# A change to a kernel

A Trainium2 kernel in raw Bass. Each change is traced through the code before it is run; then its result is given, and at the end why.

## The inputs

From the reference program:

~~~python
D_MODEL = 1024
BATCH = 1
SEQ = 512
DEPTH = 1
HEAD_DIM = 64
NSA_HEADS = 8
NSA_KV_GROUPS = 2
NSA_HPG = NSA_HEADS // NSA_KV_GROUPS
CMP_BLOCK = 32
CMP_STRIDE = 16
CMP_HIDDEN = 256
SEL_BLOCK = 64
SEL_TOPK = 16
NSA_WINDOW = 512
Q_BLOCK = 128
FORCE_SCORE = 1e6
DIL_GROUPS = ((128, 1), (512, 4), (2048, 16))
DIL_HPG = 4
DIL_HEADS = DIL_HPG * len(DIL_GROUPS)
DIL_BLOCK = 128
D_FF = -(-8 * D_MODEL // (3 * 256)) * 256
NSA_Q = NSA_HEADS * HEAD_DIM
NSA_KV = 3 * 2 * NSA_KV_GROUPS * HEAD_DIM
NSA_GATE = NSA_HEADS * 3
DIL_QKV = 3 * DIL_HEADS * HEAD_DIM
MERGE_GATE = 2 * D_MODEL
IN_SPLITS = tuple(int(c) for c in np.cumsum([NSA_Q, NSA_KV, NSA_GATE, DIL_QKV]))
D_IN = NSA_Q + NSA_KV + NSA_GATE + DIL_QKV + MERGE_GATE
NSA_OUT = NSA_HEADS * HEAD_DIM
DIL_OUT = DIL_HPG * HEAD_DIM
N_ALIBI = NSA_HEADS + DIL_HEADS
EPS = 1e-6
NEG_INF = -1e30
TINY = 1e-30
kernel_name = "hybrid_nsa_dilated_alibi_trunk"
_drawn_inputs = setup_inputs
def setup_inputs(seed: int = 0) -> dict:
    key = jax.random.key(seed)
    ks = jax.random.split(key, 16)
    def nrm(k, shape, fan):
        return jax.random.normal(k, shape, jnp.float32) * (fan ** -0.5)
    def gain(k, shape):
        return 1.0 + 0.01 * jax.random.normal(k, shape, jnp.float32)
    return {
        "x": jax.random.normal(ks[0], (BATCH, SEQ, D_MODEL), jnp.float32),
        "norm_mix": gain(ks[1], (DEPTH, D_MODEL)),
        "w_in": nrm(ks[2], (DEPTH, D_MODEL, D_IN), D_MODEL),
        "pe_k": 0.1 * jax.random.normal(ks[3], (DEPTH, CMP_BLOCK, HEAD_DIM), jnp.float32),
        "pe_v": 0.1 * jax.random.normal(ks[4], (DEPTH, CMP_BLOCK, HEAD_DIM), jnp.float32),
        "w_ck1": nrm(ks[5], (DEPTH, CMP_BLOCK * HEAD_DIM, CMP_HIDDEN), CMP_BLOCK * HEAD_DIM),
        "w_ck2": nrm(ks[6], (DEPTH, CMP_HIDDEN, HEAD_DIM), CMP_HIDDEN),
        "w_cv1": nrm(ks[7], (DEPTH, CMP_BLOCK * HEAD_DIM, CMP_HIDDEN), CMP_BLOCK * HEAD_DIM),
        "w_cv2": nrm(ks[8], (DEPTH, CMP_HIDDEN, HEAD_DIM), CMP_HIDDEN),
        "w_up_nsa": nrm(ks[9], (DEPTH, NSA_OUT, D_MODEL), NSA_OUT),
        "w_up_dil": nrm(ks[10], (DEPTH, DIL_OUT, D_MODEL), DIL_OUT),
        "w_out": nrm(ks[11], (DEPTH, D_MODEL, D_MODEL), D_MODEL),
        "norm_ffn": gain(ks[12], (DEPTH, D_MODEL)),
        "w_ffn_in": nrm(ks[13], (DEPTH, D_MODEL, 2 * D_FF), D_MODEL),
        "w_ffn_out": nrm(ks[14], (DEPTH, D_FF, D_MODEL), D_FF),
        "norm_final": gain(ks[15], (D_MODEL,)),
    }
def setup_inputs(seed=0):
    import zlib
    import numpy as np
    out = dict(_drawn_inputs(seed))
    spreads = {}
    factors = {'norm_mix': 8.0, 'pe_k': 8.0, 'pe_v': 10.514, 'norm_ffn': 33.077, 'norm_final': 32.717}
    for name, (base, spread) in spreads.items():
        noise = np.random.default_rng([zlib.crc32(name.encode()), seed]).standard_normal(out[name].shape)
        drawn = base * np.exp(spread * noise) if base else spread * noise
        out[name] = __import__('jax').numpy.asarray(drawn.astype(out[name].dtype))
    for name, factor in factors.items():
        out[name] = (out[name] * factor).astype(out[name].dtype)
    return out
~~~

## The kernel

This version passes the check below. Parts that the changes do not touch are left out, as marked.

~~~python
from contextlib import ExitStack
import concourse.bass as bass
from concourse import mybir
F32 = mybir.dt.float32
F32R = mybir.dt.float32r
I32 = mybir.dt.int32
ALU = mybir.AluOpType
ACT = mybir.ActivationFunctionType
AX = mybir.AxisListType
P = 128
D = 1024
S = 512
KC = D // P
TT = S // P
HD = 64
# ... lines 16 to 18 left out
FF = 2816
FT = FF // P
CMP = 32
PP = 16
CH = 256
EPS = 1e-6
NEG = -1e30
TINY = 1e-30
QSCALE = HD ** -0.5
# ... lines 28 to 32 left out
VA_N = 280
U_CMP, U_QB, U_KB, U_VB, U_QA, U_KA, U_VA, U_GM, U_UP, U_WO, U_IN, U_OUT = 0, 1, 4, 7, 10, 12, 13, 14, 22, 26, 30, 52
N_UNITS = U_OUT + FT // 2
SLOT = KC * VA_N
# ... lines 37 to 42 left out
DIL_STEPS = [(0, (1, 2)), (0, (3, 0)), (1, (0, 1, 2, 3)), (2, (0, 1, 2, 3))]
# ... lines 44 to 49 left out
def schedule():
# ... lines 51 to 89 left out
    halves = [(n, 4 * h) for n in tile for h in range(2)]
    ended = []
    def parts(count):
        for _ in range(count):
# ... lines 94 to 118 left out
TILE_BANK = {}
# ... lines 120 to 140 left out
def trunk(nc, x, norm_mix, w_in, pe_k, pe_v, w_ck1, w_ck2, w_cv1, w_cv2, w_up_nsa, w_up_dil,
          w_out, norm_ffn, w_ffn_in, w_ffn_out, norm_final, out, scratch):
    with ExitStack() as ctx:
        def sem(name):
            return ctx.enter_context(nc.semaphore(name))
        def at(name, shape, offset, dt=F32):
            return nc.alloc_sbuf_tensor_at(name, [P, *shape], dt, offset=offset)
        A = BASE
        E = A + 32768
        Fo = E + 26624
        B = Fo + 10240
        C = B + 6 * 4 * SLOT
        Dd = C + 16384
        G = Dd + 36864
        H = G + 4 * 4400
        nhi, nlo = (at(f"n_{k}", [KC, S], A + o, F32R) for k, o in (("hi", 0), ("lo", 16384)))
        raw = [at(f"w_raw{i}", [SLOT], B + 4 * SLOT * i) for i in range(2)]
        whi = [at(f"w_hi{i}", [SLOT], B + 4 * SLOT * (2 + i), F32R) for i in range(2)]
        wlo = [at(f"w_lo{i}", [SLOT], B + 4 * SLOT * (4 + i), F32R) for i in range(2)]
# ... lines 160 to 178 left out
        pt = at("probs_t", [2, 2, 512], Fo)
# ... lines 180 to 198 left out
        st = at("st", [4, 8], G + 15936)
# ... lines 200 to 203 left out
        de = at("de", [NG, TT, 2], G + 16640)
        dz = at("dz", [NG, TT, 2], G + 16736)
        dw = at("dw", [NG, TT, 2], G + 16832)
        dwl = at("dwl", [2, TT, 2], G + 16928)
        rrow = at("rrow", [S], H + 12288)
        rdiag = at("r_diag", [TT, P], H + 8192)
        ones = at("ones", [P], G + 17024)
        rhalf = at("rhalf", [2, TT], H + 14368)
        ctmp = at("cmp_tmp", [2, S], Fo)
        ya = at("ya", [4, S], H)
        yb = at("yb", [2, S], H + 8192)
# ... lines 215 to 217 left out
        x2 = at("x2", [TT, D], C)
        hhi, hlo = (at(f"h_{k}", [KC, S], Dd + o, F32R) for k, o in (("hi", 0), ("lo", 16384)))
        mt = at("merge_tmp", [2, 3, S], Fo - 2048)
        actt = at("act_t", [FT, S], A)
        ahi, alo = (at(f"a_{k}", [2, 2, S], A + 45056 + o, F32R) for k, o in (("hi", 0), ("lo", 8192)))
# ... lines 223 to 228 stand in the diff
        ps = [ctx.enter_context(nc.psum_tensor(f"bank{i}", [P, 512], F32)) for i in range(8)]
        x_in = [sem(f"x_in{i}") for i in range(TT)]
        rows_in, w2_in, gfin_in, x2_in = sem("rows_in"), sem("w2_in"), sem("gfin_in"), sem("x2_in")
        wck_in = [sem("wck_k_in"), sem("wck_v_in")]
        raw_full = [sem("raw_full0"), sem("raw_full1")]
        hi_done, lo_done, w_used = sem("hi_done"), sem("lo_done"), sem("w_used")
        pool_step, consts_ready = sem("pool_step"), sem("consts_ready")
        dve_step = sem("dve_step")
        rows_turned, cvec_ready = sem("rows_turned"), sem("cvec_ready")
        ss_ready, n_turned, n_hi, n_lo = (sem(k) for k in ("ss_ready", "n_turned", "n_hi", "n_lo"))
        first_raw, first_hi, first_lo = (sem(k) for k in ("first_raw", "first_hi", "first_lo"))
        r_ready, rdiag_ready, r_spread, rrow_ready, ones_ready = (
            sem(k) for k in ("r_ready", "rdiag_ready", "r_spread", "rrow_ready", "ones_ready"))
        cmp_tile_evac, rhalf_ready = sem("cmp_tile_evac"), sem("rhalf_ready")
        tile_ready, tile_evac_act, tile_evac_dve = (sem(k) for k in ("tile_ready", "tile_evac_act", "tile_evac_dve"))
        gm_tanh = sem("gm_tanh")
        cmp_tile_ready, blk_zeroed, blk_same, blk_cross, h_ready, h_tanh, h_rows_ready, h_spun, hs_ready = (
            sem(k) for k in ("cmp_tile_ready", "blk_zeroed", "blk_same", "blk_cross", "h_ready",
                              "h_tanh", "h_rows_ready", "h_spun", "hs_ready"))
        kv_ready, kv_evac = sem("kv_ready"), sem("kv_evac")
        v_rows_out = [sem("v_rows1_out"), sem("v_rows2_out")]
        v_rows_in = [sem("v_rows1_in"), sem("v_rows2_in")]
# ... lines 251 to 258 stand in the diff
        gate_tanh, gate_ready = sem("gate_tanh"), sem("gate_ready")
        s_ready, s_max, s_exp, p_ready, t_ready, t_evac, o_ready, y_evac = (
            sem(k) for k in ("s_ready", "s_max", "s_exp", "p_ready", "t_ready", "t_evac", "o_ready", "y_evac"))
        y_hi, y_lo = sem("y_hi"), sem("y_lo")
        ab_ready, m_sum, m_hi, m_lo = (sem(k) for k in ("ab_ready", "m_sum", "m_hi", "m_lo"))
        wo_ready, x2_sum, x2_ss, h_turned, h_hi, h_lo = (
            sem(k) for k in ("wo_ready", "x2_sum", "x2_ss", "h_turned", "h_hi", "h_lo"))
        gu_ready, g_scaled, gu_tanh, gt_mul, gu_free = (
            sem(k) for k in ("gu_ready", "g_scaled", "gu_tanh", "gt_mul", "gu_free"))
        a_hi, a_lo, fo_ready, x3_sum, x3_ss, fin_ready, out_done = (
            sem(k) for k in ("a_hi", "a_lo", "fo_ready", "x3_sum", "x3_ss", "fin_ready", "out_done"))
        xg_ready, r3_ready, last_ready, eps_ready, part_ready, root_ready = (
            sem(k) for k in ("xg_ready", "r3_ready", "last_ready", "eps_ready", "part_ready", "root_ready"))
        def slot_view(ring, u, k, n):
            return ring[u % 2][:, 0:k * n].rearrange("p (k n) -> p k n", k=k)
        def unit_used(u):
            if u == U_CMP:
                return cmp_tile_ready, 2
            if u < U_UP:
                return tile_ready, LAST_TILE[u] - 1
            if u < U_WO:
                return ab_ready, 2 * (u - U_UP) + 2
# ... lines 281 to 286 stand in the diff
            c, found = 0, []
            for b, i in NSA_STEPS[n % 5]:
                found.append((b, i, c, P * (i + 1)))
                c += P * (i + 1)
            return found
        v_rows = [nc.dram_tensor(f"v_rows{g}", (S, 256), F32, kind="Internal").ap() for g in (1, 2)]
        def blk_part(eng, a, g, s):
            rows = slice(HD * s, HD * s + HD)
            src = ctmp[HD * g:HD * g + HD, a, :].rearrange("p (s q c) -> p s q c", s=2, q=8)[:, s]
            code = cvec[rows, 16 + PP * a:32 + PP * a].rearrange("p (b q) -> p b q", q=8)
            for b in range(2):
                ins = eng.tensor_tensor(
                    blk[a][rows, 8 * b:8 * b + 8, g, 0:31], src[:, :, b:b + 31],
                    code[:, b, :].unsqueeze(2).to_broadcast([HD, 8, 31]), ALU.add)
# ... lines 301 to 303 left out
        def _(sp_):
            w_in_v = w_in[0].rearrange("(k p) n -> p k n", p=P)
            def load(u):
                if u >= 2:
                    sp_.wait_ge(lo_done, u - 1)
# ... lines 309 to 325 left out
                elif u < U_WO:
                    cols = slice(256 * (u - U_UP), 256 * (u - U_UP) + 256)
# ... lines 328 to 389 left out
            def load_in(s, j, count):
                sp_.wait_ge(lo_done, count)
# ... lines 392 to 400 left out
            with sp_.Fori(0, FT // 4) as i:
                for s in range(2):
                    sp_.wait_ge(lo_done, i * 2 + (U_OUT + s - 1))
# ... lines 404 to 408 left out
            for t in range(TT - 1):
                sp_.wait_ge(fin_ready, t + 1)
                sp_.dma_start(out[0, P * t:P * t + P, :], xg[:, t, :]).then_inc(out_done, 16)
            sp_.wait_ge(last_ready, 1)
            sp_.dma_start(out[0, P * (TT - 1):S, 512:1024], xg[:, TT - 1, 512:1024]).then_inc(out_done, 16)
            sp_.wait_ge(out_done, 16 * (TT + 1))
        @block.gpsimd
        def _(pool):
            steps = [0]
            def link(ins):
                steps[0] += 1
                ins.then_inc(pool_step, 1)
                pool.wait_ge(pool_step, steps[0])
# ... lines 422 to 424 left out
            pool.iota(dist[:], [[-1, S]], base=384, channel_multiplier=1).then_inc(consts_ready, 1)
# ... lines 426 to 435 left out
            pool.wait_ge(n_turned, KC)
# ... lines 437 to 447 left out
            pool.wait_ge(vc_zeroed, 1)
            for r in range(4):
                rows = slice(CMP * r, CMP * r + CMP)
                pool.tensor_copy(vcst[rows, r, :, :], vc[rows, :, :]).then_inc(vc_ready, 1)
            for f in range(KC):
# ... lines 453 to 463 stand in the diff
                act.wait_ge(raw_full[u % 2], raw_count(u))
                if u >= 2:
                    act.wait_ge(*unit_used(u - 2))
                n = unit_parts(u)[1]
                act.copy(whi[u % 2][:, 0:n], raw[u % 2][:, 0:n]).then_inc(hi_done, 1)
# ... lines 469 to 474 left out
            act.copy(whi[0][:, 0:1024], raw[0][:, 0:1024]).then_inc(first_hi, 1)
            for t in range(TT):
# ... lines 477 to 479 left out
                act.activation(xsq[:, t % 2, :], xs[:, t, :], ACT.Square,
                               accum_out=st[:, 0, t:t + 1]).then_inc(ss_ready, 1)
            act.wait_ge(cvec_ready, 1)
            def turned_hi(k):
                act.wait_ge(n_turned, k + 1)
                act.activation(nhi[:, k, :], ps[k % 4][:], ACT.Copy, scale=cvec[:, k:k + 1]).then_inc(n_hi, 1)
# ... lines 486 to 488 left out
            act.copy(whi[0][:, 1024:2048], raw[0][:, 1024:2048]).then_inc(hi_done, 1)
            for k in range(5, KC):
                turned_hi(k)
            def tile(n):
# ... lines 493 to 500 left out
                elif by_act(n):
# ... lines 502 to 504 left out
                    if u == U_VA:
                        act.activation(gate[:, a, :], b[:, 256:VA_N], ACT.Tanh, scale=rhalf[:, 0, a:a + 1]).then_inc(gate_tanh, 1)
# ... lines 507 to 509 left out
                    act.activation(dst, b[:, 0:256], ACT.Copy, scale=st[:, 3, a:a + 1]).then_inc(tile_evac_act, 1)
            def gate_of_merge(n):
                act.wait_ge(tile_evac_dve, evac_count(n))
                f = 2 * (TILES[n][0] - U_GM) + TILES[n][1]
                act.activation(gm[:, f, :], gm[:, f, :], ACT.Tanh, scale=0.5).then_inc(gm_tanh, 1)
            def cmp_hidden():
                act.wait_ge(h_ready, 1)
                act.activation(th[:], ps[2][:, 0:CH], ACT.Tanh, scale=0.5).then_inc(h_tanh, 1)
            def cmp_spin():
                act.wait_ge(h_spun, 1)
                act.copy(hs[:].rearrange("p m kv c -> p (m kv c)"), ps[3][:, 0:CH]).then_inc(hs_ready, 1)
            def nsa_exps(n):
                segments = nsa_segments(n)
                for r in range(2):
                    act.wait_ge(s_max, 2 * n + r + 1)
                    for k, (b, i, c, w) in enumerate(segments):
                        v = len(segments) * r + k
                        q = sp[n % 2][:, r, c:c + w]
                        ins = act.activation(q, q, ACT.Exp, scale=-1.0, bias=ust[:, n % 2, 0, v:v + 1],
                                             accum_out=ust[:, n % 2, 1, v:v + 1])
                ins.then_inc(s_exp, 1)
            def y_split_hi(part):
                if part == 0:
                    act.wait_ge(do_evac, 4)
                    act.wait_ge(t_ready, 2 * NSA_N)
                    act.copy(yhi[:, 4:6, :], yb[:]).then_inc(y_hi, 1)
                    act.wait_ge(y_evac, 3)
                    act.copy(yhi[:, 0:3, :], ya[:, 0:3, :]).then_inc(y_hi, 1)
                else:
                    act.wait_ge(y_evac, 4)
                    act.copy(yhi[:, 3, :], ya[:, 3, :]).then_inc(y_hi, 1)
            for job, n in SCHEDULE:
# ... lines 542 to 547 left out
                elif job == "dil_scores":
                    g, tiles = DIL_STEPS[n % 4]
                    for hh in range(2):
                        act.wait_ge(ds_max, 2 * n + hh + 1)
                        for i in tiles:
                            a, b = dil_cuts(g)[i]
                            ins = act.activation(dp[:, hh, a:b], dp[:, hh, a:b], ACT.Exp, scale=-1.0,
                                                 bias=dm[:, g, i, hh:hh + 1], accum_out=dm[:, g, i, 2 + hh:3 + hh])
                    ins.then_inc(ds_exp, 1)
                elif job == "dil_merge":
                    act.wait_ge(de_sub, n + 1)
                    act.activation(de[:], de[:], ACT.Exp).then_inc(de_exp, 1)
                elif job == "dil_turn":
                    act.wait_ge(dt_ready, 2 * n + 1)
# ... lines 562 to 568 stand in the diff
                elif job == "cmp_turn":
                    for g in range(2):
                        act.wait_ge(ct_ready, g + 1)
                        act.copy(pct[g][:], ps[g][:]).then_inc(pct_ready, 1)
                elif job == "part":
                    if n[1] == 0 and TILES[n[0]][1] == 0:
# ... lines 575 to 579 left out
                elif job == "turn":
                    if n == 0:
                        act.wait_ge(do_ready, 8)
                    elif n > 1:
                        act.wait_ge(o_ready, n - 1)
                    for r in range(2):
                        act.wait_ge(t_ready, 2 * n + r + 1)
                        act.copy(npt[:, n % 2, r, :], ps[4 + r][:]).then_inc(t_evac, 1)
# ... lines 588 to 591 left out
            for f in range(KC):
# ... lines 593 to 595 left out
                act.copy(mhi[:, f, :], mt[:, f % 2, 2, :]).then_inc(m_hi, 1)
            for u in range(U_WO + 1, U_IN + 1):
                split_hi(u)
            for t in range(TT):
# ... lines 600 to 605 left out
                for v in ((), (0,), (), (1, 2, 3))[t]:
# ... lines 607 to 609 left out
                    act.activation(sq[:], x2[:, v, :], ACT.Square, accum_out=st[:, 1, v:v + 1]).then_inc(x2_ss, 1)
            def ffn_in(i, s):
                o = 1 - s
                act.wait_ge(raw_full[o], i * 32 + (raw_count(U_IN + 1 + s)))
                act.wait_ge(gu_ready, i * 2 + (s + 1))
                act.copy(whi[o][:, 0:2048], raw[o][:, 0:2048]).then_inc(hi_done, 1)
            def tanh_gate(i, s):
                act.wait_ge(g_scaled, i * 2 + (s + 1))
                act.wait_ge(gt_mul, i * 2 + (s + 1))
                act.activation(tg[:, s, :], gs[:, s, :], ACT.Tanh, scale=0.5).then_inc(gu_tanh, 1)
            with act.Fori(0, FT // 2 - 1) as i:
                for s in range(2):
                    ffn_in(i, s)
                    tanh_gate(i, s)
            for s in range(2):
                ffn_in(FT // 2 - 1, s)
                if s:
                    act.copy(ahi[:, 0, :, :], actt[:, 0:2, :]).then_inc(a_hi, 1)
                tanh_gate(FT // 2 - 1, s)
            act.wait_ge(gu_free, 24)
            with act.Fori(0, FT // 4) as i:
                for s in range(2):
                    o = 1 - s
                    act.wait_ge(w_used, i * 2 + (s + 3))
# ... lines 634 to 650 stand in the diff
                act.wait_ge(r3_ready, t + 1)
# ... lines 652 to 667 stand in the diff
            act.dma_start(out[0, P * (TT - 1):S, 0:512], xg[:, TT - 1, 0:512]).then_inc(out_done, 16)
        @block.vector
        def _(dve):
            steps = [0]
            def link(ins):
                steps[0] += 1
                ins.then_inc(dve_step, 1)
                dve.wait_ge(dve_step, steps[0])
            def split_lo(u):
                dve.wait_ge(hi_done, u + 1)
                n = unit_parts(u)[1]
                dve.tensor_tensor(wlo[u % 2][:, 0:n], raw[u % 2][:, 0:n], whi[u % 2][:, 0:n].bitcast(F32),
                                  ALU.subtract).then_inc(lo_done, 1)
            def rsqrt(ss, v, y, t1, done=None):
                link(dve.tensor_scalar(v, ss, 1.0 / D, EPS, ALU.mult, ALU.add))
                link(dve.tensor_scalar(t1.bitcast(I32), v.bitcast(I32), 1, None, ALU.logical_shift_right))
                link(dve.tensor_scalar(y.bitcast(I32), t1.bitcast(I32), -1.0, float(0x5F3759DF), ALU.mult, ALU.add))
                for step in range(3):
                    link(dve.tensor_tensor(t1, y, y, ALU.mult))
                    link(dve.scalar_tensor_tensor(out=t1, in0=t1, scalar=-0.5, in1=v, op0=ALU.mult, op1=ALU.mult))
                    last = dve.scalar_tensor_tensor(out=y, in0=t1, scalar=1.5, in1=y, op0=ALU.add, op1=ALU.mult)
                    if done and step == 2:
                        last.then_inc(done[0], 1)
                        dve.wait_ge(*done)
# ... lines 692 to 697 left out
            def spread_r(norm, bank):
                dve.wait_ge(r_spread, norm + 1)
                dve.tensor_copy(rrow[:], ps[bank][:]).then_inc(rrow_ready, 1)
                dve.wait_ge(rrow_ready, norm + 1)
# ... lines 702 to 707 left out
            for k in range(KC):
# ... lines 709 to 711 left out
                if k == 4:
                    dve.wait_ge(hi_done, 1)
                    dve.tensor_tensor(wlo[0][:, 1024:2048], raw[0][:, 1024:2048], whi[0][:, 1024:2048].bitcast(F32),
                                      ALU.subtract).then_inc(lo_done, 1)
# ... lines 716 to 719 left out
            dve.tensor_scalar(rhalf[:, 0, :], st[:, 3, 0:4], 0.5, None, ALU.mult).then_inc(rhalf_ready, 1)
            def turned_lo(lo, hi, bank, gain, t, half, done):
# ... lines 722 to 726 left out
                ins.then_inc(done, 1)
# ... lines 728 to 753 left out
            def tile(n):
# ... lines 755 to 767 left out
                elif not by_act(n):
# ... lines 769 to 784 left out
                    scale = QSCALE if u < U_KB or U_QA <= u < U_KA else 1.0
# ... lines 786 to 799 left out
            def cmp_kv():
                link(dve.memset(kc[:], 0.0))
                dve.wait_ge(kv_ready, 1)
                for g in range(2):
                    rows, cols = slice(HD * g, HD * g + HD), slice(CMP * g, CMP * g + CMP)
# ... lines 805 to 810 left out
            def dil_scores(n):
                g, tiles = DIL_STEPS[n % 4]
                if n >= 4:
                    dve.wait_ge(dt_ready, 2 * (n - 4) + 2)
                base, width = ((0, 256), (256, P), (384, P))[g]
                for hh in range(2):
                    h = 2 * (n // 4) + hh
                    dve.wait_ge(ds_ready, 2 * n + hh + 1)
# ... lines 819 to 849 left out
            def dil_scale(n):
                half, m = n // 4, n % 4
                g, tiles = DIL_STEPS[m]
# ... lines 853 to 856 left out
                for hh in range(2):
                    for i in tiles:
                        a, b = dil_cuts(g)[i]
                        w = dw[:, 0, i, hh:hh + 1] if g == 0 else dwl[:, g - 1, i, hh:hh + 1]
                        ins = dve.tensor_scalar(dp[:, hh, a:b], dp[:, hh, a:b], w, None, ALU.mult)
                    ins.then_inc(dp_ready, 1)
# ... lines 863 to 873 stand in the diff
                    dve.wait_ge(do_ready, n + 1)
                    dve.tensor_copy(y, ps[4][:]).then_inc(do_evac, 1)
                elif n % 4 == 3:
                    dve.wait_ge(do_ready, n + 1)
                    dve.wait_ge(do_evac, 2 * (n // 4) + 1)
                    yv = y.rearrange("p (t r) -> p r t", r=4)
                    dve.tensor_tensor(yv, ps[5][:].rearrange("p (r t) -> p r t", r=4), yv, ALU.add).then_inc(do_evac, 1)
            def cmp_scores():
                dve.wait_ge(cs_ready, 1)
                dve.wait_ge(cbias_ready, 1)
                for i in range(TT):
                    dst, bias = (v[:, i].rearrange("p (g j) n -> p j g n", g=2) for v in (sc, cbias))
                    src = ps[i // 2][:, 256 * (i % 2):256 * (i % 2) + 256].rearrange("p (j g n) -> p j g n", j=4, g=2)
                    ins = dve.tensor_tensor(dst, src, bias, ALU.add)
# ... lines 888 to 890 left out
                link(dve.tensor_reduce(cst[:, 0], s3, AX.X, ALU.max))
# ... lines 892 to 906 left out
            def scores(n):
                if n == 0:
                    dve.wait_ge(dt_ready, 16)
# ... lines 910 to 920 left out
            def scale(n):
# ... lines 922 to 1011 left out
            def residual(t, factor, ready, done):
                for half in range(2):
                    dve.wait_ge(ready, 2 * t + half + 1)
                    q = x2[:, t, 512 * half:512 * half + 512]
                    dve.scalar_tensor_tensor(out=q, in0=ps[2 * t + half][:], scalar=factor, in1=q,
                                             op0=ALU.mult, op1=ALU.add).then_inc(done, 1)
# ... lines 1018 to 1030 left out
            def ffn_in_lo(i, s):
                o = 1 - s
                dve.wait_ge(hi_done, i * 2 + (U_IN + 2 + s))
                dve.tensor_tensor(wlo[o][:, 0:2048], raw[o][:, 0:2048], whi[o][:, 0:2048].bitcast(F32),
                                  ALU.subtract).then_inc(lo_done, 1)
            def ffn_in_act(i, s):
                dve.wait_ge(gu_ready, i * 2 + (s + 2))
# ... lines 1038 to 1041 left out
                dve.scalar_tensor_tensor(out=tm[:, s, :], in0=tg[:, s, :], scalar=1.0, in1=gs[:, s, :],
                                         op0=ALU.add, op1=ALU.mult).then_inc(gt_mul, 1)
# ... lines 1044 to 1055 left out
            for s in range(2):
                ffn_in_lo(FT // 2 - 1, s)
                if s:
                    dve.wait_ge(a_hi, 1)
                    dve.tensor_tensor(alo[:, 0, :, :], actt[:, 0:2, :], ahi[:, 0, :, :].bitcast(F32),
                                      ALU.subtract).then_inc(a_lo, 1)
                ffn_in_act(FT // 2 - 1, s)
            dve.wait_ge(gu_free, 24)
            with dve.Fori(0, FT // 4) as i:
                for s in range(2):
                    o = 1 - s
                    dve.wait_ge(a_hi, i * 2 + (s + 2))
                    dve.tensor_tensor(alo[:, o, :, :], actt[:, bass.ds(i * 4 + (2 * s + 2), 2), :],
                                      ahi[:, o, :, :].bitcast(F32), ALU.subtract).then_inc(a_lo, 1)
                    dve.wait_ge(hi_done, i * 2 + (U_OUT + 2 + s))
                    dve.tensor_tensor(wlo[o][:, 0:2048], raw[o][:, 0:2048], whi[o][:, 0:2048].bitcast(F32),
# ... lines 1072 to 1123 stand in the diff
            def split_product(dst, w, x_, start, stop):
                pe.matmul(dst, w[0], x_[0], start=start, stop=False)
                pe.matmul(dst, w[0], x_[1], start=False, stop=False)
                return pe.matmul(dst, w[1], x_[0], start=False, stop=stop)
            def turn_rows(src, t, half, banks, done):
                for k in range(4 * half, 4 * half + 4):
                    ins = pe.transpose(ps[banks][:, P * (k % 4):P * (k % 4) + P], src[:, P * k:P * k + P], ident[:])
                ins.then_inc(done, 1)
# ... lines 1132 to 1147 left out
            def tile(n, steps=range(KC)):
                u, a = TILES[n]
                bank = TILE_BANK[n]
                if steps[0] == 0:
                    if a == 0 and n:
                        pe.wait_ge(hi_done, u + 1)
                        pe.wait_ge(lo_done, u + 1)
# ... lines 1155 to 1159 left out
                for k in steps:
                    if n == 0:
                        if k % 4 == 0:
                            pe.wait_ge(lo_done if k else first_lo, 1)
# ... lines 1164 to 1166 left out
                    if natural:
                        cols = VA_N if u == U_VA else 256
# ... lines 1169 to 1204 left out
            def dil_scores(n):
                g, tiles = DIL_STEPS[n % 4]
# ... lines 1207 to 1211 left out
                for i in tiles:
                    lo = P * (i - 1) if g == 0 and i else P * i
                    w = P * (i + 1) - lo
                    for hh in range(2):
                        rows = slice(HD * hh, HD * hh + HD)
                        ins = pe.matmul(ps[hh][:, c:c + w], qb[rows, 2 * g + t, P * i:P * i + P],
                                        kb[rows, 2 * g + t, lo:lo + w], start=True, stop=True)
                        if i == tiles[-1]:
# ... lines 1220 to 1227 stand in the diff
                    dil_evacuated(n - 1)
                if n == 0:
                    pe.wait_ge(kv_evac, 2)
                for hh in range(2):
                    pe.wait_ge(dp_ready, 2 * n + hh + 1)
                    c = 0
                    for i in tiles:
                        a, b = dil_cuts(g)[i]
                        for k in range(a, b, P):
                            ins = pe.transpose(ps[2 + hh][:, c:c + P], dp[:, hh, k:k + P], ident[:])
                            c += P
                    ins.then_inc(dt_ready, 1)
            def dil_out(n):
                g, tiles = DIL_STEPS[n % 4]
                t = n // 4
                dil_evacuated(n)
                if n >= 4 and n % 2 == 0:
                    pe.wait_ge(do_evac, 1 if n == 4 else 2)
# ... lines 1246 to 1259 left out
                ins.then_inc(do_ready, 1)
# ... lines 1261 to 1316 left out
            def spread_r(norm, bank):
                pe.wait_ge(rdiag_ready, norm + 1)
                pe.matmul(ps[bank][:], ones[:], rdiag[:].rearrange("p t q -> p (t q)"),
                          start=True, stop=True).then_inc(r_spread, 1)
# ... lines 1321 to 1350 left out
            for f in range(KC):
# ... lines 1352 to 1354 left out
                if f % 2 == 0:
                    pe.wait_ge(hi_done, u + 1)
                    pe.wait_ge(lo_done, u + 1)
                if f >= 2:
                    pe.wait_ge(m_sum, f - 1)
                w = [slot_view(r, u, 6, 256) for r in (whi, wlo)]
                for k, (lo, hi) in ((1, (4, 6)), (0, (0, 4))):
                    if f == 0 and k:
                        pe.wait_ge(y_lo, 2)
                    for c in range(lo, hi):
                        if f == 0 and c == 3:
                            pe.wait_ge(y_lo, 3)
                        ins = split_product(ps[2 * (f % 2) + k][:], [v[:, c, P * (f % 2):P * (f % 2) + P] for v in w],
                                            (yhi[:, c, :], ylo[:, c, :]), c == lo, c == hi - 1)
                ins.then_inc(ab_ready, 1)
            def to_tokens(act_pairs, w_pairs, tiles, first, last, done, between=None, halves=(0, 1)):
                for t in tiles:
                    for half in halves:
                        for k in range(2):
                            ins = split_product(
                                ps[2 * t + half][:], [v[:, k, P * t:P * t + P] for v in act_pairs],
                                [v[:, k, 512 * half:512 * half + 512] for v in w_pairs],
                                first and k == 0, last and k == 1)
                        if last:
                            ins.then_inc(done, 1)
                    if between and t:
                        between(t - 1)
                return ins
            def w_out_unit(c, tiles, between=None):
                return to_tokens([v[:, 2 * c:2 * c + 2, :] for v in (mhi, mlo)],
                                 [slot_view(r, U_WO + c, 2, D) for r in (whi, wlo)], tiles, c == 0, c == 3,
                                 wo_ready, between)
            def turn_x2(t):
                for half in range(2):
                    pe.wait_ge(x2_sum, 2 * t + half + 1)
                    turn_rows(x2[:, t, :], t, half, 2 * t + half, h_turned)
            for c in range(4):
                pe.wait_ge(m_hi, 2 * c + 2)
                pe.wait_ge(m_lo, 2 * c + 2)
                pe.wait_ge(hi_done, U_WO + c + 1)
                pe.wait_ge(lo_done, U_WO + c + 1)
                if c == 0:
                    w_out_unit(c, (2, 3))
                    pe.wait_ge(m_sum, KC)
# ... lines 1399 to 1421 stand in the diff
            def ffn_out(s, tiles, first, last, halves=(0, 1)):
                return to_tokens((ahi[:, s], alo[:, s]), [slot_view(r, s, 2, D) for r in (whi, wlo)],
                                 tiles, first, last, fo_ready, None, halves)
            pe.wait_ge(hi_done, U_OUT + 1)
            pe.wait_ge(lo_done, U_OUT + 1)
            pe.wait_ge(a_lo, 1)
            ffn_out(0, (2, 3), True, False)
            pe.wait_ge(gu_free, 24)
            ffn_out(0, (0, 1), True, False).then_inc(w_used, 1)
            pe.wait_ge(hi_done, U_OUT + 2)
            pe.wait_ge(lo_done, U_OUT + 2)
            pe.wait_ge(a_lo, 2)
            ffn_out(1, range(TT), False, False).then_inc(w_used, 1)
            with pe.Fori(1, FT // 4 - 1) as i:
                for s in range(2):
                    pe.wait_ge(hi_done, i * 2 + (U_OUT + s + 1))
                    pe.wait_ge(lo_done, i * 2 + (U_OUT + s + 1))
                    pe.wait_ge(a_lo, i * 2 + (s + 1))
                    ffn_out(s, range(TT), False, False).then_inc(w_used, 1)
            pe.wait_ge(hi_done, N_UNITS - 2)
            pe.wait_ge(lo_done, N_UNITS - 2)
            pe.wait_ge(a_lo, FT // 2 - 2)
            ffn_out(0, range(TT), False, False).then_inc(w_used, 1)
            pe.wait_ge(hi_done, N_UNITS - 1)
            pe.wait_ge(lo_done, N_UNITS - 1)
            pe.wait_ge(a_lo, FT // 2 - 1)
            ffn_out(1, (0, 1), False, False)
            pe.wait_ge(hi_done, N_UNITS)
# ... lines 1450 to 1459 stand in the diff
    base = 896 + 512 * (g - 1)
    return [(base + P * i, base + P * i + P) for i in range(TT)]
BASE = 16512
_INS = ['x', 'norm_mix', 'w_in', 'pe_k', 'pe_v', 'w_ck1', 'w_ck2', 'w_cv1', 'w_cv2', 'w_up_nsa', 'w_up_dil',
        'w_out', 'norm_ffn', 'w_ffn_in', 'w_ffn_out', 'norm_final']
def kernel(**inputs):
# ... lines 1466 to 1475 left out
    args.append(nc.dram_tensor("out_0_dram", (1, S, D), F32, kind="ExternalOutput").ap())
    args.append([[nc.dram_tensor(f"scratch_{half}_{k}", (S, 4 if k < 2 else 2), F32, kind="Internal").ap()
# ... lines 1478 to 1482 left out
~~~

## The check

Each version is built for the chip and then run in the instruction-level simulator with its race detector on. The run must end, and the outputs must be finite and agree with the reference within bounds. A version can fail by a data race, a semaphore race, a deadlock, NaN or inf, wrong values, a read of memory that it has not written, or a refusal by the build. The simulator fills memory that was never written with NaN and refuses most reads of bytes that still belong to an earlier tile.

## Change 1, to the kernel above

~~~diff
--- before.py
+++ after.py
@@ -223,6 +223,7 @@
         tg = at("tanh_g", [2, S], A + 61440)
         tm = at("gate_mul", [2, S], A + 65536)
         gfin = at("gfin", [D], G + 512)
+        ss_end = at("ss_end", [2], G + 16416)
         sq = at("square", [D], H)
         gs = at("gate_scaled", [2, S], H + 4096)
         xg = at("xg", [TT, D], Dd)
@@ -251,8 +252,8 @@
         ds_ready, ds_max, ds_exp, dstat_out, dstat_in, de_sub, de_exp, dw_ready, dw_out, dw_in = (
             sem(k) for k in ("ds_ready", "ds_max", "ds_exp", "dstat_out", "dstat_in", "de_sub", "de_exp",
                              "dw_ready", "dw_out", "dw_in"))
-        dp_ready, dt_ready, dt_evac_act, dt_evac_dve, do_ready, do_evac = (
-            sem(k) for k in ("dp_ready", "dt_ready", "dt_evac_act", "dt_evac_dve", "do_ready", "do_evac"))
+        dp_ready, dt_ready, dt_evac, do_ready, do_evac = (
+            sem(k) for k in ("dp_ready", "dt_ready", "dt_evac", "do_ready", "do_evac"))
         cs_ready, cs_added, cs_sub, cs_exp, cp_ready, ct_ready, pct_ready = (
             sem(k) for k in ("cs_ready", "cs_added", "cs_sub", "cs_exp", "cp_ready", "ct_ready", "pct_ready"))
         cbias_ready, vc_zeroed, vc_ready = (sem(k) for k in ("cbias_ready", "vc_zeroed", "vc_ready"))
@@ -281,6 +282,9 @@
             if u < U_IN - 1:
                 return w_used, u - U_WO + 1
             return wo_ready, 2 * TT
+        def last_parts():
+            return [(2 * t + half, t, slice(512 * half, 512 * half + 512)) for t in range(TT) for half in range(2)][:7] + [
+                (7, 3, slice(512, 768)), (8, 3, slice(768, 1024))]
         def rows_of(g):
             return slice(HD * g, HD * g + HD)
         def nsa_segments(n):
@@ -453,11 +457,6 @@
                 pool.wait_ge(m_hi, f + 1)
                 pool.tensor_tensor(mlo[:, f, :], mt[:, f % 2, 2, :], mhi[:, f, :].bitcast(F32),
                                    ALU.subtract).then_inc(m_lo, 1)
-            pool.wait_ge(gfin_in, 16)
-            pool.wait_ge(h_lo, 2 * TT)
-            for t in range(TT - 1):
-                pool.wait_ge(x3_sum, 2 * t + 2)
-                pool.tensor_tensor(xg[:, t, :], x2[:, t, :], gfin[:], ALU.mult).then_inc(xg_ready, 1)
         @block.scalar
         def _(act):
             def split_hi(u):
@@ -562,7 +561,10 @@
                     if n >= 2:
                         act.wait_ge(do_ready, n - 1)
                     w = 384 if n % 4 == 1 else 512
-                    act.copy(pt[:, n % 2, 0, 0:w], ps[2][:, 0:w]).then_inc(dt_evac_act, 1)
+                    for hh in range(2):
+                        if hh:
+                            act.wait_ge(dt_ready, 2 * n + 2)
+                        act.copy(pt[:, n % 2, hh, 0:w], ps[2 + hh][:, 0:w]).then_inc(dt_evac, 1)
                 elif job == "cmp_scores":
                     act.wait_ge(cs_sub, 1)
                     act.activation(sc[:], sc[:], ACT.Exp).then_inc(cs_exp, 1)
@@ -634,17 +636,18 @@
                     act.copy(ahi[:, o, :, :], actt[:, bass.ds(i * 4 + (2 * s + 2), 2), :]).then_inc(a_hi, 1)
                     act.wait_ge(raw_full[o], i * 32 + raw_count(U_OUT + 1 + s))
                     act.copy(whi[o][:, 0:2048], raw[o][:, 0:2048]).then_inc(hi_done, 1)
-            def square(t, half):
-                n = 2 * t + half
+            def square(n):
+                _, t, cols = last_parts()[n]
                 act.wait_ge(x3_sum, n + 1)
                 if n >= 2:
                     act.wait_ge(x3_ss, n - 1)
-                cols = slice(512 * half, 512 * half + 512)
-                act.activation(sq[:, cols], x2[:, t, cols], ACT.Square, accum_out=st[:, 2, n:n + 1]).then_inc(x3_ss, 1)
+                total = ss_end[:, 0:1] if n == 8 else st[:, 2, n:n + 1]
+                act.activation(sq[:, cols], x2[:, t, cols], ACT.Square, accum_out=total).then_inc(x3_ss, 1)
             def root(t):
-                act.wait_ge(x3_ss, 2 * t + 2)
+                act.wait_ge(x3_ss, 9 if t == 3 else 2 * t + 2)
                 act.wait_ge(part_ready, t + 1)
-                act.activation(st[:, 1, t:t + 1], st[:, 2, 2 * t + 1:2 * t + 2], ACT.Sqrt, scale=1.0 / D,
+                total = ss_end[:, 0:1] if t == 3 else st[:, 2, 2 * t + 1:2 * t + 2]
+                act.activation(st[:, 1, t:t + 1], total, ACT.Sqrt, scale=1.0 / D,
                                bias=st[:, 0, 4 + t:5 + t]).then_inc(root_ready, 1)
             def final_scale(t):
                 act.wait_ge(xg_ready, t + 1)
@@ -652,16 +655,18 @@
                 act.activation(xg[:, t, :], xg[:, t, :], ACT.Copy, scale=st[:, 3, t:t + 1]).then_inc(fin_ready, 1)
             act.wait_ge(eps_ready, 1)
             act.activation(st[:, 1, 4:5], st[:, 0, 4:5], ACT.Sqrt)
-            for t in range(TT):
-                square(t, 0)
-                square(t, 1)
+            for t in range(TT - 1):
+                square(2 * t)
+                square(2 * t + 1)
                 root(t)
-                if t == 1:
-                    final_scale(0)
-                elif t == 2:
-                    final_scale(1)
-                    final_scale(2)
-            act.wait_ge(xg_ready, 2 * TT - 3)
+                if t:
+                    final_scale(t - 1)
+            square(6)
+            final_scale(2)
+            square(7)
+            square(8)
+            root(3)
+            act.wait_ge(xg_ready, TT)
             act.wait_ge(r3_ready, TT)
             act.activation(xg[:, 3, 0:512], xg[:, 3, 0:512], ACT.Copy, scale=st[:, 3, 3:4]).then_inc(fin_ready, 1)
             act.wait_ge(fin_ready, TT)
@@ -863,11 +868,6 @@
             def dil_turn(n):
                 if 1 <= n % 4 < 3:
                     dil_scale(n + 1)
-                dve.wait_ge(dt_ready, 2 * n + 2)
-                if n >= 2:
-                    dve.wait_ge(do_ready, n - 1)
-                w = 384 if n % 4 == 1 else 512
-                dve.tensor_copy(pt[:, n % 2, 1, 0:w], ps[3][:, 0:w]).then_inc(dt_evac_dve, 1)
             def dil_out(n):
                 y = yb[:, n // 4, :]
                 if n % 4 == 1:
@@ -1072,52 +1072,61 @@
                                       ALU.subtract).then_inc(lo_done, 1)
             dve.wait_ge(gfin_in, 16)
             dve.wait_ge(h_lo, 2 * TT)
-            def residual_half(t, half):
-                dve.wait_ge(fo_ready, 2 * t + half + 1)
-                q = x2[:, t, 512 * half:512 * half + 512]
-                dve.scalar_tensor_tensor(out=q, in0=ps[2 * t + half][:], scalar=rhalf[:, 1, t:t + 1], in1=q,
+            def residual_part(n):
+                _, t, cols = last_parts()[n]
+                bank = ps[2 * t + cols.start // 512][:, cols.start % 512:(cols.stop - 1) % 512 + 1]
+                dve.wait_ge(fo_ready, n + 1)
+                dve.scalar_tensor_tensor(out=x2[:, t, cols], in0=bank, scalar=rhalf[:, 1, t:t + 1], in1=x2[:, t, cols],
                                          op0=ALU.mult, op1=ALU.add).then_inc(x3_sum, 1)
             def part_mean(t):
                 dve.wait_ge(x3_ss, 2 * t + 1)
-                dve.tensor_scalar(st[:, 0, 4 + t:5 + t], st[:, 2, 2 * t:2 * t + 1], 1.0 / D, EPS,
-                                  ALU.mult, ALU.add).then_inc(part_ready, 1)
+                ins = dve.tensor_scalar(st[:, 0, 4 + t:5 + t], st[:, 2, 2 * t:2 * t + 1], 1.0 / D, EPS, ALU.mult, ALU.add)
+                if t == 3:
+                    link(ins)
+                    dve.wait_ge(x3_ss, 8)
+                    ins = dve.scalar_tensor_tensor(out=st[:, 0, 7:8], in0=st[:, 2, 7:8], scalar=1.0 / D,
+                                                   in1=st[:, 0, 7:8], op0=ALU.mult, op1=ALU.add)
+                ins.then_inc(part_ready, 1)
             def inverse_root(t):
                 v, y, w = st[:, 0, t:t + 1], st[:, 3, 4 + t:5 + t], st[:, 1, 4 + t:5 + t]
-                dve.wait_ge(x3_ss, 2 * t + 2)
+                total = ss_end[:, 0:1] if t == 3 else st[:, 2, 2 * t + 1:2 * t + 2]
+                dve.wait_ge(x3_ss, 9 if t == 3 else 2 * t + 2)
                 dve.wait_ge(part_ready, t + 1)
-                link(dve.scalar_tensor_tensor(out=v, in0=st[:, 2, 2 * t + 1:2 * t + 2], scalar=1.0 / D,
+                link(dve.scalar_tensor_tensor(out=v, in0=total, scalar=1.0 / D,
                                               in1=st[:, 0, 4 + t:5 + t], op0=ALU.mult, op1=ALU.add))
                 dve.wait_ge(root_ready, t + 1)
                 link(dve.reciprocal(y, st[:, 1, t:t + 1]))
-                link(dve.tensor_tensor(w, y, y, ALU.mult))
-                link(dve.scalar_tensor_tensor(out=w, in0=w, scalar=-0.5, in1=v, op0=ALU.mult, op1=ALU.mult))
-                dve.scalar_tensor_tensor(out=st[:, 3, t:t + 1], in0=w, scalar=1.5, in1=y,
-                                         op0=ALU.add, op1=ALU.mult).then_inc(r3_ready, 1)
-            def gained_half(half):
-                dve.wait_ge(x3_sum, 2 * TT - 1 + half)
-                cols = slice(512 * half, 512 * half + 512)
-                dve.tensor_tensor(xg[:, 3, cols], x2[:, 3, cols], gfin[:, cols], ALU.mult).then_inc(xg_ready, 1)
-            residual_half(0, 0)
+                link(dve.scalar_tensor_tensor(out=w, in0=y, scalar=y, in1=v, op0=ALU.mult, op1=ALU.mult))
+                link(dve.tensor_scalar(w, w, -0.5, 1.5, ALU.mult, ALU.add))
+                dve.tensor_tensor(st[:, 3, t:t + 1], w, y, ALU.mult).then_inc(r3_ready, 1)
+            def gained(t, first, cols=slice(0, D)):
+                dve.wait_ge(x3_sum, first)
+                dve.tensor_tensor(xg[:, t, cols], x2[:, t, cols], gfin[:, cols], ALU.mult).then_inc(xg_ready, 1)
+            residual_part(0)
             part_mean(0)
-            residual_half(0, 1)
-            residual_half(1, 0)
+            residual_part(1)
+            residual_part(2)
             part_mean(1)
             inverse_root(0)
-            residual_half(1, 1)
+            residual_part(3)
+            gained(0, 2)
             inverse_root(1)
-            residual_half(2, 0)
+            residual_part(4)
+            gained(1, 4)
             part_mean(2)
-            residual_half(2, 1)
+            residual_part(5)
+            gained(2, 6)
             inverse_root(2)
-            residual_half(3, 0)
+            residual_part(6)
+            gained(3, 7, slice(0, 512))
+            residual_part(7)
+            gained(3, 8, slice(512, 768))
+            residual_part(8)
             part_mean(3)
-            dve.wait_ge(xg_ready, TT - 1)
-            gained_half(0)
-            residual_half(3, 1)
-            gained_half(1)
+            gained(3, 9, slice(768, 1024))
             inverse_root(3)
             dve.wait_ge(r3_ready, TT)
-            dve.wait_ge(xg_ready, TT + 1)
+            dve.wait_ge(xg_ready, TT + 2)
             dve.tensor_scalar(xg[:, 3, 512:1024], xg[:, 3, 512:1024], st[:, 3, 3:4], None, ALU.mult).then_inc(last_ready, 1)
         @block.tensor
         def _(pe):
@@ -1220,8 +1229,7 @@
                             ins.then_inc(ds_ready, 1)
                     c += w
             def dil_evacuated(n):
-                pe.wait_ge(dt_evac_act, n + 1)
-                pe.wait_ge(dt_evac_dve, n + 1)
+                pe.wait_ge(dt_evac, 2 * n + 2)
             def dil_turn(n):
                 g, tiles = DIL_STEPS[n % 4]
                 if n:
@@ -1399,23 +1407,33 @@
                 ins = w_out_unit(c, range(2 if c == 0 else TT), turn_x2 if c == 3 else None)
                 if c < 3:
                     ins.then_inc(w_used, 1)
-            turn_x2(TT - 1)
-            pe.wait_ge(h_lo, 2 * TT - 1)
             pe.sem_inc(gu_ready, 1)
-            def ffn_in(i, s, first=False):
+            def ffn_first():
+                pe.wait_ge(hi_done, U_IN + 1)
+                pe.wait_ge(lo_done, U_IN + 1)
+                for tokens, ready in ((slice(0, 256), TT), (slice(256, S), 2 * TT)):
+                    pe.wait_ge(h_lo, ready)
+                    for half in range(2):
+                        for k in range(KC):
+                            w = [slot_view(r, 0, KC, 256)[:, k, P * half:P * half + P] for r in (whi, wlo)]
+                            ins = split_product(ps[half][:, tokens], w, (hhi[:, k, tokens], hlo[:, k, tokens]),
+                                                k == 0, k == KC - 1)
+                        if ready == TT and half == 0:
+                            turn_x2(TT - 1)
+                ins.then_inc(gu_ready, 1)
+            def ffn_in(i, s, between=None):
                 pe.wait_ge(hi_done, i * 2 + (U_IN + s + 1))
                 pe.wait_ge(lo_done, i * 2 + (U_IN + s + 1))
                 pe.wait_ge(gu_free, i * 2 + (s + 1))
                 for half in range(2):
                     for k in range(KC):
-                        if first and half == 0 and k == 4:
-                            pe.wait_ge(h_lo, 2 * TT)
                         w = [slot_view(r, s, KC, 256)[:, k, P * half:P * half + P] for r in (whi, wlo)]
                         ins = split_product(ps[2 * s + half][:], w, (hhi[:, k, :], hlo[:, k, :]), k == 0, k == KC - 1)
+                        if between and half == 0 and k == 2:
+                            between()
                 ins.then_inc(gu_ready, 1)
-            ffn_in(0, 0, True)
-            spread_r(1, 4)
-            ffn_in(0, 1)
+            ffn_first()
+            ffn_in(0, 1, lambda: spread_r(1, 4))
             with pe.Fori(1, FT // 2) as i:
                 for s in range(2):
                     ffn_in(i, s)
@@ -1450,10 +1468,14 @@
             pe.wait_ge(lo_done, N_UNITS)
             pe.wait_ge(a_lo, FT // 2)
             ffn_out(0, (0, 1), False, True)
-            for t in (2, 3):
-                for half in range(2):
-                    ffn_out(1, (t,), False, False, (half,))
-                    ffn_out(0, (t,), False, True, (half,))
+            for n, t, cols in last_parts()[4:]:
+                for s in (1, 0):
+                    for k in range(2):
+                        w = [slot_view(r, s, 2, D)[:, k, cols] for r in (whi, wlo)]
+                        bank = ps[2 * t + cols.start // 512][:, cols.start % 512:(cols.stop - 1) % 512 + 1]
+                        ins = split_product(bank, [v[:, s, k, P * t:P * t + P] for v in (ahi, alo)], w,
+                                            False, n != 7 and s == 0 and k == 1)
+                ins.then_inc(fo_ready, 1)
 def dil_cuts(g):
     if g == 0:
         return [(B_OFF[i], B_OFF[i] + (256 if i else P)) for i in range(TT)]
~~~

### Trace

1. The diff, in order.
 - `ss_end`: 8 bytes per partition at G+16416.
 - `dt_evac_act` and `dt_evac_dve` merge into `dt_evac`.
 - `last_parts()` lists nine output pieces. Bank 7 is cut into columns 0:256 and 256:512.
 - Pool loses the `xg` products and their waits.
 - ACT copies both `ps[2]` and `ps[3]` into `pt`. `square`, `root` and the final order are reworked.
 - DVE loses its `pt` copy. It gets `residual_part`, a longer `part_mean(3)`, a rewritten Newton step and `gained`.
 - PE: `dil_evacuated` waits on one count. `ffn_first` splits tokens, `turn_x2(3)` moves, and `spread_r(1, 4)` moves inside `ffn_in(0, 1)`. The last FFN-out loop walks `last_parts()[4:]`.

2. `ss_end` placement. `st` is 4*8*4 = 128 bytes at G+15936, so it ends at G+16064, and `de` starts at G+16640. The new 8 bytes end at G+16424. Lines 200 to 203 are left out, so a neighbour there cannot be named. The first access to `ss_end` is ACT's accumulator write in `square(8)`. Its readers wait for `x3_ss` 9, so they never read it unwritten.

3. Dilated evacuation. Does `pt` stay protected? For n=0, `dt_ready` 1 then 2 gate the two copies, and `dt_evac` reaches 2 = 2*0+2. For n=5 the waits are 11 and 12, reuse waits for `do_ready` 4 (steps 0 to 3 done), and `dt_evac` reaches 12. For n=7 it reaches 16. The single `do_ready` wait precedes both hh copies. The DVE waits removed here guarded its own copy of bank 3 into `pt`. Later `dp` rewrites still have `dt_ready, 2 * (n - 4) + 2`, and `scores(0)` has `dt_ready, 16`. This closes on the printed lines.

4. `ffn_first` on PE. Tokens 0:256 are tiles 0 and 1, so `h_lo` 4 covers their four halves; tokens 256:512 wait for 8. Banks 0 and 1 held tile 0's transposes, whose low parts are counted by then. `gu_free` 1 is no longer awaited, but for banks 0 and 1 the `h_lo` wait covers the readers named by `turn_rows`. Bank 0 gets two groups. The second start clears the bank's written bits, yet the first group is finished and its data stays. `turn_x2(3)` writes banks 6 and 7 between groups and has its own `x2_sum` 7 and 8 waits. It precedes the `h_lo` 8 wait, so that count can be reached.

5. `pe.sem_inc(gu_ready, 1)` now comes before `turn_x2(TT - 1)` and the old `h_lo` 7 wait. Can ACT overwrite `whi[1]` while tile 3 of w_out unit 3 still reads it? This increment, standing alone, does not signal that tile 3's matmuls are complete. ACT's preceding loop, however, squares `x2[:, v, :]` for v=3 at t=3. Its exact waits are left out, but that data follows tile 3's residual and hence its matmuls. No failure is shown by the printed lines.

6. `spread_r(1, 4)` now sits behind `lo_done` 32 and `gu_free` 2, after three k-steps of bank 2. Bank 4 is distinct from bank 2, and `h_lo` 8 has already been met. Whether DVE asks for `r_spread` 2 before producing `lo_done` 32 lies in the left-out lines 1044 to 1055. No cycle can be stated from the print.

7. The tail's counts. DVE runs residual 0, mean 0 (`x3_ss` 1), residuals 1 and 2, mean 1 (`x3_ss` 3), root 0. ACT's square 2 follows `root(0)`, which needs only `part_ready` 1, so both proceed. In the middle, mean 2 needs `x3_ss` 5. Square 4 follows `final_scale(0)`, which needs `xg_ready` 1 and `r3_ready` 1, both already issued by DVE. At the end, mean 3 needs `x3_ss` 7 and 8. Square 6 follows `final_scale(1)` and square 7 follows `final_scale(2)`, needing `xg_ready` 3 and `r3_ready` 3, which precede residual 6 on DVE. Square 8 raises `x3_ss` to 9. `xg_ready` ends at 3+3 = 6 = TT+2. ACT's wait for 4 covers columns 0:512 of tile 3. No cycle appears.

8. Values of the tail. `part_mean(3)` forms s6/D + EPS, and `link` orders the update adding s7/D. The root and `v` add s8/D. The new Newton form gives w = y*y*v, then 1.5 - 0.5w, times y, equal to the old one. `sq` reuse: square 8 writes 768:1024 after `x3_ss` 7, so square 5's write is over. `xg` overlays `hhi`, but `gained(0, 2)` follows `x3_sum` 2, itself behind `fo_ready`, hence behind all FFN-in matmuls. `gfin_in` is still awaited by DVE. The removed Pool block leaves nothing uncovered.

9. The last PE loop. `fo_ready` is 4 after tiles 0 and 1, then 5, 6 and 7 for banks 4, 5 and 6. For n=7, columns 512:768 give `ps[7][:, 0:256]`: twelve matmuls, the last with stop False, and `fo_ready` becomes 8. For n=8, columns 768:1024 give `ps[7][:, 256:512]`, twelve more and `fo_ready` 9. Both pieces add onto bits set earlier, so the sums are complete.

10. Is anything between n=7 and n=8 on PE? The loop body has no `wait_ge`. DVE's `residual_part(7)` does `dve.wait_ge(fo_ready, n + 1)` = 8, then reads `ps[7][:, 0:256]`. Only n=7's increment releases it, while PE goes straight on to write `ps[7][:, 256:512]`. DVE waits for nothing from n=8, and PE waits for nothing from `x3_sum`. So a TensorE write and a VectorE read of bank 7, on all four quadrants, are unordered. Do disjoint columns save it? The Trainium skill's PSUM page says no: a TensorE write with a VectorE access in one bank and quadrant collides even at disjoint columns, and must be guarded by bank and quadrant, not address. A synchronised mid-group read is allowed, but here only the bytes are synchronised.

11. Did the old loop share this? It finished all of bank 7 before `fo_ready` 8, and DVE read 512 columns with no later PE write. The exposure comes from this change. By the matmul page's rate, n=8 streams 12*256 columns, over a microsecond at 2.4 GHz. DVE's 256-column read falls inside that window unless DVE is late.

12. Forecast: steps 3, 7 and 8 close, while 2, 5 and 6 leave only unseen lines. Step 10 stands on printed lines and is unordered on every schedule. The expected first failure is a PSUM bank conflict on bank 7 between PE's piece 8 and DVE's read of piece 7.

Verdict before the run: it fails with a data race (chance of passing: 21 in 100).

### Result

The version failed with a data race.

~~~text
PsumBankConflict: PSUM bank conflict (core 0): DVE READ(bank7) and the earlier PE WRITE(bank7) both use PSUM bank 7, partitions 0-31, and nothing orders them: the earlier instruction is PE instruction #3931 and engine DVE is only synchronized with PE instructions through #3919.
Prior Instruction I-5581 :  PE Matmult out=[dt.float32@bank7_set+256:[[512, 128], [1, 256]]] in=[dt.float32r@w_hi0_53_set+1792:[[2240, 128], [1, 256]], dt.float32r@a_lo_127_set+896:[[2048, 128], [1, 128]]] start_tensor_calc=False stop_tensor_calc=True tile_size=(128, 128) tile_position=(0, 0)  update:S[fo_ready]++1
Current Instruction I-2287 : DVE TensorScalarPtr wait:S[fo_ready]>=8 out=[dt.float32@x2_121_set+3584:[[4096, 128], [1, 256]]] in=[dt.float32@bank7_set:[[512, 128], [1, 256]], dt.float32@rhalf_115_set+7:[[8, 128], [1, 1]], dt.float32@x2_121_set+3584:[[4096, 128], [1, 256]]] op0=AluOpType.mult reverse0=False op1=AluOpType.add reverse1=False apply_transpose=False is_tensor_scalar_addr=False is_scalar_tensor_tensor=True is_tensor_tensor_scan=False negate_second_output=False  update:S[x3_sum]++1
~~~

## Trying a fix

Step 10 found it: DVE's `residual_part(7)`, waiting `fo_ready`>=8 (PE #3919), reads bank 7 while piece 8 (PE #3931) writes it. Before piece 8, PE must wait for that read, `x3_sum` 8. This keeps the split; nothing reads banks 0 and 1 between `ffn_first`'s groups.

~~~diff
--- before.py
+++ after.py
@@ -1470,4 +1470,6 @@
             ffn_out(0, (0, 1), False, True)
             for n, t, cols in last_parts()[4:]:
+                if n == 8:
+                    pe.wait_ge(x3_sum, 8)
                 for s in (1, 0):
                     for k in range(2):
~~~

Piece 8 now starts only after DVE's eighth `x3_sum` increment, so the read of piece 7 is over. That increment needs `fo_ready` 8, never 9, and the ninth comes after the wait, so neither a cycle nor a semaphore race appears. Remaining risks are hidden later faults: the read of an unclosed accumulation group, and `ss_end` overlapping an array on a left-out line. Chance of passing: 84 in 100.

The patched version stopped with an error in the simulator.

~~~text
RuntimeError: Attempt to read from psum tensor bank7 but that data is in the middle of an accumulation group. 
~~~

### A second try, on top of the first

The bank conflict is gone; an open group now shows, so the first patch fell short. The message names `bank7` alone. `residual_part(7)` is likely the reader: at `fo_ready` 8 piece 7's last matmul has run with stop False, set by `n != 7 and s == 0 and k == 1`, and PE now waits on `x3_sum` 8 before piece 8, whose stop would come later. This repair is to close the group over all columns read and keep PE out of bank 7 during the read. Stopping piece 7 alone would let piece 8 continue with start False after a stop, which no printed run has shown accepted. So PE ends bank 7 with matmuls of 512 columns and one stop; DVE and ACT keep both pieces, and `fo_ready` ends at 8.

~~~diff
--- before.py
+++ after.py
@@ -1076,5 +1076,5 @@
                 _, t, cols = last_parts()[n]
                 bank = ps[2 * t + cols.start // 512][:, cols.start % 512:(cols.stop - 1) % 512 + 1]
-                dve.wait_ge(fo_ready, n + 1)
+                dve.wait_ge(fo_ready, min(n + 1, 8))
                 dve.scalar_tensor_tensor(out=x2[:, t, cols], in0=bank, scalar=rhalf[:, 1, t:t + 1], in1=x2[:, t, cols],
                                          op0=ALU.mult, op1=ALU.add).then_inc(x3_sum, 1)
@@ -1469,7 +1469,5 @@
             pe.wait_ge(a_lo, FT // 2)
             ffn_out(0, (0, 1), False, True)
-            for n, t, cols in last_parts()[4:]:
-                if n == 8:
-                    pe.wait_ge(x3_sum, 8)
+            for n, t, cols in last_parts()[4:7] + [(7, 3, slice(512, 1024))]:
                 for s in (1, 0):
                     for k in range(2):
@@ -1477,5 +1475,5 @@
                         bank = ps[2 * t + cols.start // 512][:, cols.start % 512:(cols.stop - 1) % 512 + 1]
                         ins = split_product(bank, [v[:, s, k, P * t:P * t + P] for v in (ahi, alo)], w,
-                                            False, n != 7 and s == 0 and k == 1)
+                                            False, s == 0 and k == 1)
                 ins.then_inc(fo_ready, 1)
 def dil_cuts(g):
~~~

Columns 512:1024 map to all of `ps[7]`, the last matmul stops that range, and PE writes nothing there afterwards. Its increment is the eighth, so both DVE pieces may wait for 8 without a cycle; `x3_sum` still reaches 9 for ACT. The cost is that PE no longer releases bank 7 in two parts. Later faults in the tail, or an unseen neighbour of `ss_end`, remain possible. Chance of passing: 90 in 100.

The patched version passed the check.

The run confirms that closing `bank7` as one group of 512 columns, before either DVE read, passes; the patched version was not run on a chip, and no hunk was tested alone. It cures the fault, and gives up the cut in PE's writes, so DVE cannot read the first half while PE makes the second. ACT and DVE keep both pieces. The first try's "PE must wait for that read" is too strong: here DVE waits for the whole bank instead.

## Why change 1 failed

The deciding rule is the PSUM page's, and the first message enforces it: guard by bank and quadrant, not by address.

The second fault has its own rule. The simulator refuses a read of data whose accumulation group is still open, even when the read is ordered against the matmuls. The page allows a synchronised read in the middle of a group on hardware, so this refusal is the simulator's.

A chip would be harmed by the first fault: the page measured TensorE writes against VectorE reads, disjoint columns included, as raising `PSUM_COLLISION`, with colliding reads mostly returning wrong data. This kernel on a chip: not run. Before the change, PE wrote nothing to bank 7 after raising `fo_ready` to 8, and its last matmul there closed the group over all 512 columns.

The trace in hindsight. The forecast was right. Step 10 decided it, resting on the counts of step 9. Neither step weighed that piece 7 ends with stop False, which the simulator refused once the conflict was gone; step 10's allowance for a mid-group read holds for the hardware.

Step 7 is false in one place: `root(0)` "needs only `part_ready` 1". It also waits for `x3_ss` 2, raised by ACT's own `square(1)` after `x3_sum` 2, which DVE's `residual_part(1)` supplies, so the finding of no cycle stands.

Steps 2, 5 and 6 rested on left-out lines. The two failing runs do not alone settle them. The patched version passed with `ss_end`, `ffn_first` and the moved `spread_r` as the change left them, which supports those steps, for the simulator only.

To carry over. When a change splits one PSUM bank's result into column pieces with separate completion counts, check whether PE can still write that bank, in the same quadrants and without waiting for the read, after the first count releases a VectorE or ScalarE read. Disjoint columns do not separate the two accesses. For the simulator, check also that the accumulation group is closed over the columns read before the read is released.
